# A change to a kernel

A Trainium2 kernel in raw Bass. Each change is traced through the code before it is run; then its result is given, and at the end why.

## The inputs

From the reference program:

~~~python
D_MODEL = 1024
BATCH = 1
SEQ = 128
DEPTH = 2
DEC_BATCH = 1
DEC_SEQ = 512
PAST_LEN = 128
GRID_W = 64
N_MIXERS = 2
N_REC_LAYERS = (DEPTH + 1) // 2
N_ATTN_LAYERS = DEPTH // 2
N_MOD = 6
EPS = 1e-6
NEG_INF = -1e30
REC_HEADS = 8
REC_DK = D_MODEL // REC_HEADS
REC_DV = D_MODEL // REC_HEADS
REC_CHUNK = 64
ATTN_HEADS = 16
ATTN_KV_HEADS = 4
ATTN_GROUPS = ATTN_HEADS // ATTN_KV_HEADS
HEAD_DIM = D_MODEL // ATTN_HEADS
WINDOW = 128
ATTN_SCALE = HEAD_DIM ** -0.5
ROPE_BASE = 10000.0
PEER_HEADS = 8
PEER_NKEYS = 128
PEER_EXPERTS = PEER_NKEYS * PEER_NKEYS
PEER_TOPK = 16
PEER_DQ = 256
PEER_DQ_HALF = PEER_DQ // 2
PEER_TOKEN_BLOCK = 128
kernel_name = 'hgrn2_swa_peer_diffusion_step'
_drawn_inputs = setup_inputs
def setup_inputs(seed: int = 0) -> dict:
    key = jax.random.key(seed)
    ks = jax.random.split(key, 23)
    D = D_MODEL
    nrm = lambda k, shape, s: jax.random.normal(k, shape, jnp.float32) * s
    return {
        'x_prompt': nrm(ks[0], (BATCH, SEQ, D), 1.0),
        'x_sample': nrm(ks[1], (DEC_BATCH, DEC_SEQ, D), 1.0),
        'c': nrm(ks[2], (DEC_BATCH, D), 1.0),
        'state_rec': nrm(ks[3], (DEC_BATCH, N_REC_LAYERS, 2, REC_HEADS, REC_DK, REC_DV), 0.5),
        'cache_k': nrm(ks[4], (DEC_BATCH, N_ATTN_LAYERS, PAST_LEN, ATTN_KV_HEADS, HEAD_DIM), 1.0),
        'cache_v': nrm(ks[5], (DEC_BATCH, N_ATTN_LAYERS, PAST_LEN, ATTN_KV_HEADS, HEAD_DIM), 1.0),
        'c_ctx': nrm(ks[6], (D,), 1.0),
        'norm_w': 1.0 + nrm(ks[7], (DEPTH, 2, D), 0.02),
        'ada_w': nrm(ks[8], (DEPTH, D, N_MOD * D), 0.5 * D ** -0.5),
        'ada_b': nrm(ks[9], (DEPTH, N_MOD * D), 0.02),
        'rec_w_in': nrm(ks[10], (N_REC_LAYERS, D, 5 * D), D ** -0.5),
        'rec_lb': nrm(ks[11], (N_REC_LAYERS, 2, REC_HEADS * REC_DK), 0.5),
        'rec_gn_w': 1.0 + nrm(ks[12], (N_REC_LAYERS, REC_DV), 0.02),
        'rec_w_out': nrm(ks[13], (N_REC_LAYERS, D, D), D ** -0.5),
        'attn_w_qkv': nrm(ks[14], (N_ATTN_LAYERS, D, (ATTN_HEADS + 2 * ATTN_KV_HEADS) * HEAD_DIM), D ** -0.5),
        'attn_qn_w': 1.0 + nrm(ks[15], (N_ATTN_LAYERS, HEAD_DIM), 0.02),
        'attn_kn_w': 1.0 + nrm(ks[16], (N_ATTN_LAYERS, HEAD_DIM), 0.02),
        'attn_sink': nrm(ks[17], (N_ATTN_LAYERS, ATTN_HEADS), 1.0),
        'attn_w_out': nrm(ks[18], (N_ATTN_LAYERS, ATTN_HEADS * HEAD_DIM, D), (ATTN_HEADS * HEAD_DIM) ** -0.5),
        'peer_w_q': nrm(ks[19], (DEPTH, D, PEER_HEADS * PEER_DQ), D ** -0.5),
        'peer_keys': nrm(ks[20], (DEPTH, PEER_HEADS, 2, PEER_NKEYS, PEER_DQ_HALF), PEER_DQ_HALF ** -0.5),
        'peer_u': nrm(ks[21], (DEPTH, PEER_EXPERTS, D), D ** -0.5),
        'peer_v': nrm(ks[22], (DEPTH, PEER_EXPERTS, D), PEER_HEADS ** -0.5),
    }
def setup_inputs(seed=0):
    import zlib
    import numpy as np
    out = dict(_drawn_inputs(seed))
    spreads = {}
    factors = {'state_rec': 8.0,
     'cache_k': 3.689,
     'cache_v': 2.963,
     'rec_gn_w': 8.0,
     'attn_qn_w': 8.0,
     'attn_sink': 64.0}
    for name, (base, spread) in spreads.items():
        noise = np.random.default_rng([zlib.crc32(name.encode()), seed]).standard_normal(out[name].shape)
        drawn = base * np.exp(spread * noise) if base else spread * noise
        out[name] = __import__('jax').numpy.asarray(drawn.astype(out[name].dtype))
    for name, factor in factors.items():
        out[name] = (out[name] * factor).astype(out[name].dtype)
    return out
~~~

## The kernel

This version passes the check below. Parts that the changes do not touch are left out, as marked.

~~~python
from contextlib import ExitStack
import numpy as np
import concourse.bass as bass
from concourse import mybir
P = 128
D = 1024
KD = D // P
CTX, LAT = 128, 512
T = CTX + LAT
NT = T // P
NMOD = 6
RH = 8
AH, AKV, HD = 16, 4, 64
HALFT = T // 2
BANK = 512
C0 = BANK - CTX
# ... lines 17 to 19 left out
PH, NK, TK = 8, 128, 16
# ... lines 21 to 26 left out
ACT = mybir.ActivationFunctionType
AX = mybir.AxisListType.X
# ... lines 29 to 77 stand in the diff
        self.nc, self.cst, self.modT, self.which = nc, cst, modT, which
        self.sq, self.hT, self.sum_ps = sq, hT, sum_ps
        self.rstd = ctx.enter_context(nc.sbuf_tensor("rstd" + tag, [P, T], F32))
        self.gain = ctx.enter_context(nc.sbuf_tensor("gain" + tag, [P, KD, 2], F32))
        self.squares = sem("norm_squares")
# ... lines 83 to 120 stand in the diff
        wst = ctx.enter_context(nc.sbuf_tensor("wo_st" + tag, [P, 4, KD, P], F32))
        ps = [ctx.enter_context(nc.psum_tensor(f"wo_ps{s}" + tag, [P, 2 * BANK], F32)) for s in range(2)]
        w_in = [sem(f"wo_in{s}") for s in range(4)]
        w_free, prod, psum_free = sem("wo_free"), sem("wo_prod"), sem("wo_psum_free")
        block = ctx.enter_context(nc.Block())
        @block.sync
        def _(sp):
            for m in range(KD):
                if m >= 4:
                    sp.wait_ge(prod, m - 3)
                sp.dma_start(wst[:, m % 4], w_out[m]).then_inc(w_in[m % 4], 16)
        @block.tensor
        def _(pe):
            for m in range(KD):
                pe.wait_ge(w_in[m % 4], 16 * (m // 4 + 1))
                if m >= 2:
                    pe.wait_ge(psum_free, m - 1)
                for k in range(KD):
                    for tok, col in segments():
                        last = nc.tensor.matmul(ps[m % 2][:, col], wst[:, m % 4, k, :], yT[:, k, tok],
                                                start=(k == 0), stop=(k == KD - 1))
                last.then_inc(prod, 1)
        @block.vector
        def _(dve):
            for m in range(KD):
                dve.wait_ge(prod, m + 1)
                for c, (tok, col) in enumerate(segments()):
                    last = nc.vector.scalar_tensor_tensor(cst.XT[:, m, tok], ps[m % 2][:, col],
                                                          modT[:, 2 * KD + m, c:c + 1], cst.XT[:, m, tok],
                                                          op0=ALU.mult, op1=ALU.add)
                last.then_inc(psum_free, 1)
def rec_mixer(nc, cst, modT, w_in_d, gn_in, masks_in, st_in, st_out, yT):
    Q_, FF_, FB_, G_, V_ = range(5)
    with nc.cleanup_on_exit(), ExitStack() as ctx:
        sb = lambda n, s, d=F32: ctx.enter_context(nc.sbuf_tensor(n, s, d))
        sem = lambda n: nc.alloc_semaphore(n)
        hT = sb("rec_hT", [P, KD, T])
        ms = sb("rec_ms", [P, RH, T])
        wst = sb("rec_wst", [P, 5, KD, P])
# ... lines 160 to 174 left out
        psA = [ctx.enter_context(nc.psum_tensor(f"rec_psA{s}", [P, 2 * BANK], F32)) for s in range(2)]
        psB = [ctx.enter_context(nc.psum_tensor(f"rec_psB{s}", [P, 2 * BANK], F32)) for s in range(2)]
        norm = Norm(nc, ctx, cst, "_rec", modT, 0, yT, hT, psA[0])
# ... lines 178 to 180 left out
        psa_read = sem("rec_psa_read")
# ... lines 182 to 193 left out
        seen = sem("rec_seen")
# ... lines 195 to 197 left out
        block = ctx.enter_context(nc.Block())
        @block.sync
        def _(sp):
            sp.dma_start(masks[:], masks_in).then_inc(small_in, 16)
            sp.dma_start(gn[:], gn_in).then_inc(small_in, 16)
            def head(h, first):
                for n in range(5):
                    if not first:
                        sp.wait_ge(proj, 5 * h + n - 4)
                    sp.dma_start(wst[:, n], w_in_d[h, n]).then_inc(wsem[n], 16)
# ... lines 208 to 220 left out
            store(RH - 1)
            sp.wait_ge(st_sv, 32 * RH)
# ... lines 223 to 230 stand in the diff
                if n == V_:
                    for t in range(NT):
                        for k in range(KD):
                            last = nc.tensor.matmul(ps[:, C0 + P * t:C0 + P * t + P], hT[:, k, P * t:P * t + P],
# ... lines 235 to 240 stand in the diff
                last.then_inc(proj, 1)
            def tiles(n, h, lhs, rhs, which=range(NT)):
                ps = psB[n % 2]
                for t in which:
                    a = slice(P * t, P * t + P)
                    last = nc.tensor.matmul(ps[:, C0 + P * t:C0 + P * t + P], lhs[:, a], rhs[:, a],
                                            start=True, stop=True)
                last.then_inc(full, 1)
            def head(h, s, nxt):
# ... lines 250 to 256 stand in the diff
                    if n == 0:
                        tiles(0, h, ksum, zz["q"])
                        continue
                    d, l = divmod(n - 1, LEVELS)
                    i = (n - 1) % 3
# ... lines 262 to 273 stand in the diff
                for d in range(2):
                    for j in range(4):
                        t = (0 if j == 3 else j + 1) if d == 0 else (0 if j == 3 else 4 - j)
# ... lines 277 to 282 stand in the diff
                for t in range(NT):
                    a, o = slice(P * t, P * t + P), psB[n % 2][:, C0 + P * t:C0 + P * t + P]
# ... lines 285 to 291 left out
                pe.wait_ge(osr, h + 1)
                for tok, col in segments():
# ... lines 294 to 300 stand in the diff
            head(RH - 2, 0, RH - 1)
# ... lines 302 to 309 stand in the diff
                for n in range(5):
                    act.wait_ge(proj, 5 * h + n + 1)
                    src = psA[n % 2][:, C0:C0 + T]
# ... lines 313 to 320 left out
                    act.drain().then_inc(psa_read, 1)
                act.sem_inc(zsem, 1)
            def squares(h):
                act.wait_ge(otr, h + 1)
                nc.scalar.activation(osq[:], oT[:], ACT.Square).then_inc(osr, 1)
# ... lines 326 to 337 left out
        def _(dve):
            norm.dve(dve)
            dve.sem_inc(zfree, 2)
            dve.sem_inc(psb_read, 2)
# ... lines 342 to 382 left out
            def head(h, s, last):
# ... lines 384 to 416 left out
                dve.sem_inc(psb_read, 1)
                dve.sem_inc(st_rdy, 1)
                dve.sem_inc(accr, 1)
# ... lines 420 to 424 left out
                dve.sem_inc(otr, 1)
                dve.sem_inc(psb_read, 1)
                dve.sem_inc(zfree, 1)
# ... lines 428 to 438 left out
            nc.vector.scalar_tensor_tensor(yT[:], yT[:], gn[:, 0:1], ms[:], op0=ALU.mult, op1=ALU.mult)
def peer_scores(nc, cst, modT, wqk, h_hi, h_lo, vals, idxs, tag):
    NS = 2 * PH
    with nc.cleanup_on_exit(), ExitStack() as ctx:
# ... lines 443 to 449 stand in the diff
        v8, i8 = sb("ps_v8", [P, NT, TK]), sb("ps_i8", [P, NT, TK], U32)
# ... lines 451 to 457 stand in the diff
        qfree, sfree = sem("ps_qfree"), sem("ps_sfree")
        seen = sem("ps_seen")
        split = sem("ps_split")
# ... lines 461 to 508 stand in the diff
                    n = 2 * i + s
                    act.wait_ge(qpr, n + 1)
                    nc.scalar.activation(qT[s][:], psA[s][:, C0:C0 + T], ACT.Copy)
                    act.drain()
                    act.sem_inc(qcp, 1)
                    act.sem_inc(qfree, 1)
                    act.wait_ge(spr, n + 1)
                    act.wait_ge(top, n + 1)
                    nc.scalar.activation(sc[s][:].rearrange("p t x -> p (t x)"), psB[s][:, C0:C0 + T], ACT.Copy)
                    act.drain()
                    act.sem_inc(scp, 1)
                    act.sem_inc(sfree, 1)
        @block.vector
        def _(dve):
            norm.dve(dve)
            dve.sem_inc(top, 2)
            dve.wait_ge(split, 1)
            nc.vector.tensor_tensor(h_lo[:], hT[:], h_hi[:], ALU.subtract)
            with dve.Fori(0, NS // 2) as i:
                for s in range(2):
                    n = 2 * i + s
                    dve.wait_ge(scp, n + 1)
                    dve.sem_inc(seen, 1)
# ... lines 532 to 541 left out
                    for t in range(NT):
                        nc.vector.max_index(i8[:, t, 8:16], v8[:, t, 8:16], sc2[:, t, :])
                    dve.drain()
# ... lines 545 to 551 stand in the diff
        sem = lambda n: nc.alloc_semaphore(n + tag)
# ... lines 553 to 557 left out
        eq = [sb(f"sl_eq{s}", [P, W, TK]) for s in range(2)]
# ... lines 559 to 581 stand in the diff
                nc.vector.tensor_tensor(cand[:], vt[:, 0:PH, :].unsqueeze(3).to_broadcast([P, PH, TK, TK]),
                                        vt[:, PH:, :].unsqueeze(2).to_broadcast([P, PH, TK, TK]), ALU.add)
# ... lines 584 to 599 left out
                dve.drain().then_inc(ex_in, 1)
# ... lines 601 to 617 left out
                dve.wait_ge(ex_out, t + 1)
# ... lines 619 to 622 left out
                nc.vector.tensor_tensor(row[:, 2, :].rearrange("p (h k) -> p h k", k=TK),
                                        row[:, 2, :].rearrange("p (h k) -> p h k", k=TK),
                                        den[:].unsqueeze(2).to_broadcast([P, PH, TK]), ALU.mult)
                dve.drain().then_inc(rows, 1)
                dve.wait_ge(trs, t + 1)
# ... lines 628 to 680 stand in the diff
            def rows(i, s, first):
# ... lines 682 to 688 stand in the diff
            for s in range(2):
                rows(0, s, True)
            with act.Fori(1, NBL // 2) as i:
                for s in range(2):
                    rows(i, s, False)
        @block.sync
        def _(sp):
            with sp.Fori(0, NBL // 2) as i:
                for s in range(2):
                    sp.wait_ge(blk, 2 * i + s + 1)
                    sp.dma_start(gates[:, ds(2 * i + s, 1)].rearrange("p o j t -> p (o j t)"),
                                 gs[s][:].rearrange("p j t -> p (j t)")).then_inc(sv[s], 16)
            for s in range(2):
                sp.wait_ge(sv[s], 16 * (NBL // 2))
def peer_experts(nc, cst, modT, uT, v, gates, h_hi, h_lo, tag):
    J, TB = 4, 32
    NG = NK // J
    with nc.cleanup_on_exit(), ExitStack() as ctx:
        sb = lambda n, s, d=F32: ctx.enter_context(nc.sbuf_tensor(n + tag, s, d))
        sem = lambda n: nc.alloc_semaphore(n + tag)
# ... lines 709 to 730 left out
        block = ctx.enter_context(nc.Block())
# ... lines 732 to 831 left out
        def _(dve):
# ... lines 833 to 853 left out
            def add_up(g, k):
                dve.wait_ge(vp, KD * g + k + 1)
                dst = facc[:, k, :].rearrange("p (a x) -> p a x", a=2)
                nc.vector.tensor_tensor(dst, psV[k % 2][:, :, 0:HALFT], dst, ALU.add).then_inc(vr, 1)
# ... lines 858 to 881 left out
            for k in range(KD):
                for c, tok in ((0, slice(0, CTX)), (1, slice(CTX, T))):
# ... lines 884 to 890 stand in the diff
        with ExitStack() as c1:
            vals = c1.enter_context(nc.sbuf_tensor("vals" + tag, [P, NT, 2 * PH, TK], F32))
# ... lines 893 to 899 stand in the diff
KC0 = 2 * P
KCOLS = 2 * P + LAT
def attn_project(nc, cst, modT, a, zT, ktp, vp):
    NZ = NQ + NKV
    with nc.cleanup_on_exit(), ExitStack() as ctx:
        sb = lambda n, s, d=F32: ctx.enter_context(nc.sbuf_tensor(n, s, d))
        sem = lambda n: nc.alloc_semaphore(n)
        hT = sb("ap_hT", [P, KD, T])
        wst = [sb(f"ap_wst{s}", [P, KD, P]) for s in range(2)]
# ... lines 909 to 914 left out
        gain = sb("ap_gain", [P, NZ])
        vctx = sb("ap_vctx", [P, AKV * HD])
        psA = [ctx.enter_context(nc.psum_tensor(f"ap_psA{s}", [P, 2 * BANK], F32)) for s in range(2)]
        psB = ctx.enter_context(nc.psum_tensor("ap_psB", [P, 2 * BANK], F32))
        psR = [ctx.enter_context(nc.psum_tensor(f"ap_psR{s}", [P, LAT], F32)) for s in range(2)]
        norm = Norm(nc, ctx, cst, "_ap", modT, 0, zT[:, 0:KD, :], hT, psA[0])
        w_in = [sem(f"ap_w_in{s}") for s in range(2)]
# ... lines 922 to 926 left out
        zc = sem("ap_zc")
# ... lines 928 to 937 left out
        block = ctx.enter_context(nc.Block())
        @block.sync
        def _(sp):
            for s in range(2):
                sp.dma_start(wst[s][:], a["wqk_att"][s]).then_inc(w_in[s], 16)
# ... lines 943 to 951 left out
            with sp.Fori(1, NZ // 2) as i:
                for s in range(2):
                    sp.wait_ge(pr, 2 * i + s - 1)
                    sp.dma_start(wst[s][:], a["wqk_att"][2 * i + s]).then_inc(w_in[s], 16)
            sp.wait_ge(outr, 1)
            sp.dma_start(a["new_k"], zT[:, NQ:NZ, 0:CTX]).then_inc(outs, 16)
# ... lines 958 to 960 left out
            sp.wait_ge(cache_in, 64 * NKV)
# ... lines 962 to 976 stand in the diff
                last.then_inc(pr, 1)
            def sums(n, s, first=False):
                pe.wait_ge(zc, n + 3)
# ... lines 980 to 984 left out
            def turned(n, s):
                pe.wait_ge(nz, n + 1)
# ... lines 987 to 999 stand in the diff
            turned(NZ - 2, 0)
            turned(NZ - 1, 1)
            pe.wait_ge(v_in, 16)
            for t in range(NT):
                for k in range(KD):
                    last = nc.tensor.matmul(values(t), hT[:, k, P * t:P * t + P], wv[:, k, :],
                                            start=(k == 0), stop=(k == KD - 1))
# ... lines 1007 to 1014 stand in the diff
                nc.scalar.activation(zT[:, ds(n, 1), :].rearrange("p o t -> p (o t)"), src, ACT.Copy)
                nc.scalar.activation(sqz[s][:], src, ACT.Square)
                act.drain().then_inc(zc, 1)
# ... lines 1018 to 1031 left out
        def _(dve):
# ... lines 1033 to 1036 left out
            dve.sem_inc(ro, 2)
# ... lines 1038 to 1084 left out
    NU = len(units)
# ... lines 1086 to 1091 left out
        sb = lambda n, s, d=F32: ctx.enter_context(nc.sbuf_tensor(n, s, d))
        sem = lambda n: nc.alloc_semaphore(n)
# ... lines 1094 to 1113 left out
        block = ctx.enter_context(nc.Block())
# ... lines 1115 to 1119 left out
        def _(sp):
            sp.dma_start(mask[:], a["win_mask"]).then_inc(c_in, 16)
            sp.dma_start(sink[:], a["sinks"]).then_inc(c_in, 16)
# ... lines 1123 to 1127 left out
                def score(v):
                    c, b, h = units[v]
                    pe.wait_ge(mr, NU * r + v + 1)
                    q, out = qs[c][:, P * b:P * b + P], psS[v % 4]
                    ks = keys(b)
                    if b == 0:
                        last = nc.tensor.matmul(out[:, 0:P], q, ktp[:, p, h, P:2 * P], start=True, stop=True)
                    else:
                        nc.tensor.matmul(out[:, 0:P], q, ktp[:, p, h, 0:P], start=True, stop=True)
                        n = len(ks) - 1
                        last = nc.tensor.matmul(out[:, P:P + n * P], q, ktp[:, p, h, P * ks[1]:P * ks[1] + n * P],
                                                start=True, stop=True)
                    last.then_inc(sf, 1)
# ... lines 1141 to 1237 left out
def program(nc, a, stage):
    with ExitStack() as ctx:
        sb = lambda n, s, d=F32: ctx.enter_context(nc.sbuf_tensor(n, s, d))
        cst = Const()
        cst.XT = sb("XT", [P, KD, T])
        cst.cond = sb("cond", [P, KD, 2])
        cst.ones = sb("ones", [P, P])
        cst.ident = sb("ident", [P, P])
        cst.normw = None
        normw = [sb(f"normw{l}", [P, 2, KD, 2]) for l in range(2)]
        cst.iota = sb("iota", [P, P])
        mods = [sb(f"modT{l}", [P, NMOD * KD, 2]) for l in range(2)]
        with ExitStack() as c1:
# ... lines 1251 to 1254 left out
            def _(sp):
                sp.dma_start(cst.cond[:], a["cond"]).then_inc(ld, 16)
                sp.dma_start(cst.XT[:], a["xT"]).then_inc(ld, 16)
                sp.dma_start(cst.ident[:], a["ident"]).then_inc(ld, 16)
                for l in range(2):
                    sp.dma_start(normw[l][:], a["normw"][l]).then_inc(ld, 16)
                sp.dma_start(cst.iota[:], a["iota"]).then_inc(ld, 16)
                sp.wait_ge(ld, 96)
            @block.scalar
            def _(act):
                act.wait_ge(ld, 96)
                nc.scalar.activation(cst.cond[:], cst.cond[:], ACT.Silu).then_inc(sil, 1)
                act.wait_ge(sil, 1)
            @block.vector
# ... lines 1269 to 1276 stand in the diff
            rec_mixer(nc, cst, mods[0], a["rec_w_in"], a["rec_gn"], a["masks"], a["state"], a["new_state"], yT)
# ... lines 1278 to 1284 stand in the diff
                zT = c1.enter_context(nc.sbuf_tensor("zT", [P, NQ + NKV, T], F32))
                ktp = c1.enter_context(nc.sbuf_tensor("ktp", [P, NKV, 2, KCOLS], F32))
                vp = c1.enter_context(nc.sbuf_tensor("vp", [P, NKV, 2, NT + 1, P], F32))
                attn_project(nc, cst, mods[1], a, zT, ktp, vp)
                yT = c1.enter_context(nc.sbuf_tensor("yTa", [P, KD, T], F32))
# ... lines 1290 to 1292 left out
        with ExitStack() as c1:
# ... lines 1294 to 1296 left out
            def _(sp):
                sp.dma_start(a["yT"], cst.XT[:]).then_inc(sv, 16)
                sp.wait_ge(sv, 16)
# ... lines 1300 to 1309 left out
def attention_constants():
    p, t = np.arange(P), np.arange(LAT)
    nf, grid = HD // 4, 64
    e, part = p % 32, (p % HD) // 32
# ... lines 1314 to 1328 left out
def kernel(**inputs):
# ... lines 1330 to 1332 left out
    L = x["ada_w"].shape[0]
    f = np.ascontiguousarray
    tok = np.concatenate([x["x_prompt"][0], x["x_sample"][0]], 0)
    cond = np.stack([x["c_ctx"], x["c"][0]], -1)
    arr = {
        "xT": f(tok.reshape(T, KD, P).transpose(2, 1, 0)),
# ... lines 1339 to 1345 stand in the diff
        "masks": level_masks(),
        "state": f(x["state_rec"][0, 0]),
        "rec_w_out": f(x["rec_w_out"][0].reshape(KD, P, KD, P).transpose(2, 1, 0, 3)),
    }
    if STAGE >= 2:
        arr["iota"] = f(np.broadcast_to(np.arange(P, dtype=np.float32), (P, P)))
        wq = x["peer_w_q"].reshape(L, KD, P, PH, 2, P).transpose(0, 4, 3, 2, 1, 5)
        keys = x["peer_keys"].transpose(0, 2, 1, 4, 3)[:, :, :, :, None, :]
# ... lines 1354 to 1385 left out
~~~

## The check

Each version is built for the chip and then run in the instruction-level simulator with its race detector on. The run must end, and the outputs must be finite and agree with the reference within bounds. A version can fail by a data race, a semaphore race, a deadlock, NaN or inf, wrong values, a read of memory that it has not written, or a refusal by the build. The simulator fills memory that was never written with NaN and refuses most reads of bytes that still belong to an earlier tile. The race detector takes semaphore waits and drains, with what follows from them, as order. Queue order serves between TensorE's matmuls and transposes, except in the row-tile case below; on another engine it does not order a compute instruction's write after an earlier compute instruction's read, whatever the distance. It also counts as data races, when nothing orders them, two engines on one PSUM bank and 32-partition quadrant, reads included; two matmuls from different row tiles of one tiling mode into one bank and quadrant; and two Pool instructions in which different Q7 cores both read or both write the same 16 partitions, the cores being counted from each operand's start partition. A wait on an engine's compute instruction covers its earlier compute instructions. Most reads of SBUF or PSUM bytes last written under another tensor's name are refused, padding included.

## Change 1, to the kernel above

~~~diff
--- before.py
+++ after.py
@@ -29,49 +29,77 @@
 ds = bass.ds
 def segments():
     return ((slice(0, CTX), slice(C0, BANK)), (slice(CTX, T), slice(BANK, BANK + LAT)))
+class Modulation:
+    PIECES = NMOD * D // 512
+    def __init__(self, nc, ctx, cst, ada_w, adab_in, modT, tag):
+        sb = lambda n, s: ctx.enter_context(nc.sbuf_tensor(n + tag, s, F32))
+        sem = lambda n: nc.alloc_semaphore(n + tag)
+        self.nc, self.cst, self.ada_w, self.adab_in, self.modT = nc, cst, ada_w, adab_in, modT
+        self.wst = [sb(f"ada_wst{s}", [P, KD, 512]) for s in range(2)]
+        self.rows = [sb(f"ada_rows{s}", [2, 512]) for s in range(2)]
+        self.adab = sb("ada_bias", [P, NMOD * KD, 2])
+        self.ps_rows = ctx.enter_context(nc.psum_tensor("ada_psr" + tag, [2, 512], F32))
+        self.ps_cols = ctx.enter_context(nc.psum_tensor("ada_psc" + tag, [P, 4, 2], F32))
+        self.w_in = [sem(f"ada_w_in{s}") for s in range(2)]
+        self.b_in = sem("ada_b_in")
+        self.rowp = sem("ada_rowp")
+        self.rowc = sem("ada_rowc")
+        self.colp = sem("ada_colp")
+        self.colr = sem("ada_colr")
+    def start(self, sp):
+        sp.dma_start(self.adab[:], self.adab_in).then_inc(self.b_in, 16)
+    def sp(self, sp, n, s):
+        sp.wait_ge(self.rowp, n + 1)
+        sp.dma_start(self.wst[s][:], self.ada_w[n]).then_inc(self.w_in[s], 16)
+    def pe(self, pe, rnd, n, s):
+        nc = self.nc
+        pe.wait_ge(self.w_in[s], 16 * rnd + 16)
+        for k in range(KD):
+            last = nc.tensor.matmul(self.ps_rows[:], self.cst.cond[:, k, :], self.wst[s][:, k, :],
+                                    start=(k == 0), stop=(k == KD - 1))
+        last.then_inc(self.rowp, 1)
+        pe.wait_ge(self.rowc, n + 1)
+        pe.wait_ge(self.colr, n + 1)
+        for m in range(4):
+            last = nc.tensor.matmul(self.ps_cols[:, m, :], self.rows[s][:, P * m:P * m + P],
+                                    self.cst.ident[0:2, 0:2], start=True, stop=True)
+        last.then_inc(self.colp, 1)
+    def act(self, act, n, s):
+        act.wait_ge(self.rowp, n + 3)
+        self.nc.scalar.activation(self.rows[s][:], self.ps_rows[:], ACT.Copy).then_inc(self.rowc, 1)
+    def dve(self, dve, n):
+        dve.wait_ge(self.colp, n + 1)
+        at = ds(4 * n, 4)
+        self.nc.vector.tensor_tensor(self.modT[:, at, :], self.ps_cols[:], self.adab[:, at, :],
+                                     ALU.add).then_inc(self.colr, 1)
 def modulation(nc, cst, ada_w, adab_in, modT, tag):
     with nc.cleanup_on_exit(), ExitStack() as ctx:
-        sb = lambda n, s, d=F32: ctx.enter_context(nc.sbuf_tensor(n + tag, s, d))
-        sem = lambda n: nc.alloc_semaphore(n + tag)
-        wst = sb("ada_wst", [P, 2, 4, KD, P])
-        adab = sb("ada_bias", [P, NMOD * KD, 2])
-        ps = [ctx.enter_context(nc.psum_tensor(f"ada_ps{s}" + tag, [P, 4, 2], F32)) for s in range(2)]
-        w_in = [sem(f"ada_w_in{s}") for s in range(2)]
-        w_free = sem("ada_w_free")
-        b_in = sem("ada_b_in")
-        prod = sem("ada_prod")
-        psum_free = sem("ada_psum_free")
+        mod = Modulation(nc, ctx, cst, ada_w, adab_in, modT, tag)
         block = ctx.enter_context(nc.Block())
         @block.sync
         def _(sp):
-            sp.dma_start(adab[:], adab_in).then_inc(b_in, 16)
-            with sp.Fori(0, 6) as i:
+            mod.start(sp)
+            with sp.Fori(0, mod.PIECES // 2) as i:
                 for s in range(2):
-                    sp.wait_ge(w_free, 2 * i + s + 1)
-                    sp.dma_start(wst[:, s], ada_w[2 * i + s]).then_inc(w_in[s], 16)
+                    mod.sp(sp, 2 * i + s, s)
         @block.tensor
         def _(pe):
-            pe.sem_inc(w_free, 2)
-            with pe.Fori(0, 6) as i:
+            pe.sem_inc(mod.rowp, 2)
+            with pe.Fori(0, mod.PIECES // 2) as i:
                 for s in range(2):
-                    pe.wait_ge(w_in[s], 16 * i + 16)
-                    pe.wait_ge(psum_free, 2 * i + s + 1)
-                    for m in range(4):
-                        for k in range(KD):
-                            last = nc.tensor.matmul(ps[s][:, m, :], wst[:, s, m, k, :], cst.cond[:, k, :],
-                                                    start=(k == 0), stop=(k == KD - 1))
-                    last.then_inc(prod, 1)
-                    pe.wait_ge(prod, 2 * i + s + 1)
-                    pe.sem_inc(w_free, 1)
+                    mod.pe(pe, i, 2 * i + s, s)
+        @block.scalar
+        def _(act):
+            with act.Fori(0, mod.PIECES // 2) as i:
+                for s in range(2):
+                    mod.act(act, 2 * i + s, s)
         @block.vector
         def _(dve):
-            dve.sem_inc(psum_free, 2)
-            dve.wait_ge(b_in, 16)
-            with dve.Fori(0, 6) as i:
+            dve.sem_inc(mod.colr, 1)
+            dve.wait_ge(mod.b_in, 16)
+            with dve.Fori(0, mod.PIECES // 2) as i:
                 for s in range(2):
-                    dve.wait_ge(prod, 2 * i + s + 1)
-                    at = ds(8 * i + 4 * s, 4)
-                    nc.vector.tensor_tensor(modT[:, at, :], ps[s][:], adab[:, at, :], ALU.add).then_inc(psum_free, 1)
+                    mod.dve(dve, 2 * i + s)
 class Norm:
     def __init__(self, nc, ctx, cst, tag, modT, which, sq, hT, sum_ps):
         sem = lambda n: nc.alloc_semaphore(n + tag)
@@ -83,38 +111,42 @@
         self.sums = sem("norm_sums")
         self.inv = sem("norm_inv")
         self.root = sem("norm_root")
+        self.scaled = sem("norm_scaled")
         self.ready = sem("norm_ready")
     def act(self, act):
         nc = self.nc
-        nc.scalar.activation(self.sq[:], self.cst.XT[:], ACT.Square).then_inc(self.squares, 1)
+        for k in range(KD):
+            nc.scalar.activation(self.sq[:, k], self.cst.XT[:, k], ACT.Square).then_inc(self.squares, 1)
         act.wait_ge(self.inv, 1)
         nc.scalar.activation(self.rstd[:], self.rstd[:], ACT.Sqrt).then_inc(self.root, 1)
+        shift = self.modT[:, 3 * self.which * KD:3 * self.which * KD + KD, :]
+        for k in range(KD):
+            act.wait_ge(self.scaled, k + 1)
+            for c, tok in ((0, slice(0, CTX)), (1, slice(CTX, T))):
+                nc.scalar.activation(self.hT[:, k, tok], self.hT[:, k, tok], ACT.Identity, bias=shift[:, k, c:c + 1])
+            act.drain().then_inc(self.ready, 1)
     def pe(self, pe):
         nc = self.nc
-        pe.wait_ge(self.squares, 1)
-        for tok, col in segments():
-            for k in range(KD):
+        for k in range(KD):
+            pe.wait_ge(self.squares, k + 1)
+            for tok, col in segments():
                 last = nc.tensor.matmul(self.sum_ps[:, col], self.cst.ones[:], self.sq[:, k, tok],
                                         start=(k == 0), stop=(k == KD - 1))
         last.then_inc(self.sums, 1)
     def dve(self, dve):
-        nc, n0 = self.nc, 3 * self.which * KD
-        shift, scale = self.modT[:, n0:n0 + KD, :], self.modT[:, n0 + KD:n0 + 2 * KD, :]
-        nc.vector.scalar_tensor_tensor(self.gain[:], scale, 1.0, self.cst.normw[:, self.which],
-                                       op0=ALU.add, op1=ALU.mult)
+        nc, n0 = self.nc, (3 * self.which + 1) * KD
+        nc.vector.scalar_tensor_tensor(self.gain[:], self.modT[:, n0:n0 + KD, :], 1.0,
+                                       self.cst.normw[:, self.which], op0=ALU.add, op1=ALU.mult)
         dve.wait_ge(self.sums, 1)
         nc.vector.tensor_scalar(self.rstd[:], self.sum_ps[:, C0:C0 + T], 1.0 / D, EPS, ALU.mult, ALU.add)
         dve.drain()
         nc.vector.reciprocal(self.rstd[:], self.rstd[:]).then_inc(self.inv, 1)
         dve.wait_ge(self.root, 1)
-        nc.vector.tensor_tensor(self.hT[:], self.cst.XT[:],
-                                self.rstd[:].unsqueeze(1).to_broadcast([P, KD, T]), ALU.mult)
-        dve.drain()
         for k in range(KD):
             for c, tok in ((0, slice(0, CTX)), (1, slice(CTX, T))):
-                last = nc.vector.tensor_scalar(self.hT[:, k, tok], self.hT[:, k, tok], self.gain[:, k, c:c + 1],
-                                               shift[:, k, c:c + 1], ALU.mult, ALU.add)
-        dve.drain().then_inc(self.ready, 1)
+                nc.vector.scalar_tensor_tensor(self.hT[:, k, tok], self.cst.XT[:, k, tok], self.gain[:, k, c:c + 1],
+                                               self.rstd[:, tok], op0=ALU.mult, op1=ALU.mult)
+            dve.drain().then_inc(self.scaled, 1)
 def out_projection(nc, cst, w_out, yT, modT, tag):
     with nc.cleanup_on_exit(), ExitStack() as ctx:
         sem = lambda n: nc.alloc_semaphore(n + tag)
@@ -223,8 +255,7 @@
         @block.tensor
         def _(pe):
             norm.pe(pe)
-            pe.wait_ge(norm.ready, 1)
-            def project(h, n):
+            def project(h, n, first=False):
                 pe.wait_ge(wsem[n], 16 * h + 16)
                 pe.wait_ge(psa_read, 5 * h + max(n, 1))
                 ps = psA[n % 2]
@@ -235,6 +266,8 @@
                                                     wst[:, n, k, :], start=(k == 0), stop=(k == KD - 1))
                 else:
                     for k in range(KD):
+                        if first:
+                            pe.wait_ge(norm.ready, k + 1)
                         for tok, col in segments():
                             last = nc.tensor.matmul(ps[:, col], wst[:, n, k, :], hT[:, k, tok],
                                                     start=(k == 0), stop=(k == KD - 1))
@@ -250,7 +283,7 @@
                 zz = z[s]
                 todo = [0, 1, 2, 3, 4] if nxt is not None else []
                 for n in range(15):
-                    if n % 3 == 0 and todo:
+                    if n in (4, 9) and todo:
                         project(nxt, todo.pop(0))
                     pe.wait_ge(psb_read, NB * h + n + 1)
                     pe.wait_ge(lvl, 15 * h + n + 1)
@@ -262,12 +295,16 @@
                     tiles(n, h, zz[f"k{d}"] if l == 0 else kl[i], ql[i])
                 for d in range(2):
                     n = TR0 + d
+                    if d == 1 and todo:
+                        project(nxt, todo.pop(0))
                     pe.wait_ge(psb_read, NB * h + n + 1)
                     pe.wait_ge(accr, 3 * h + d + 1)
                     for t in range(NT):
                         last = nc.tensor.transpose(psB[n % 2][:, C0 + P * t:C0 + P * t + P],
                                                    kf[d][:, P * t:P * t + P], cst.ident[:])
                     last.then_inc(full, 1)
+                if todo:
+                    project(nxt, todo.pop(0))
                 n = UU
                 pe.wait_ge(psb_read, NB * h + n + 1)
                 pe.wait_ge(ktr, 2 * h + 2)
@@ -277,6 +314,8 @@
                         last = nc.tensor.matmul(psB[n % 2][:, BANK * d + P * j:BANK * d + P * j + P],
                                                 kt[d][:, t, :], zz["v"][:, P * t:P * t + P], start=True, stop=True)
                 last.then_inc(full, 1)
+                if todo:
+                    project(nxt, todo.pop(0))
                 n = OO
                 pe.wait_ge(psb_read, NB * h + n + 1)
                 pe.wait_ge(accr, 3 * h + 3)
@@ -294,7 +333,7 @@
                     last = nc.tensor.matmul(psB[n % 2][:, col], cst.ones[:], osq[:, tok], start=True, stop=True)
                 last.then_inc(full, 1)
             for n in range(5):
-                project(0, n)
+                project(0, n, n == 0)
             with pe.Fori(0, RH // 2 - 1) as i:
                 head(2 * i, 0, 2 * i + 1)
                 head(2 * i + 1, 1, 2 * i + 2)
@@ -302,8 +341,8 @@
             head(RH - 1, 1, None)
         @block.scalar
         def _(act):
+            act.sem_inc(psa_read, 1)
             norm.act(act)
-            act.sem_inc(psa_read, 1)
             def evacuate(h, s):
                 zz = z[s]
                 act.wait_ge(zfree, h + 1)
@@ -443,7 +482,7 @@
         sb = lambda n, s, d=F32: ctx.enter_context(nc.sbuf_tensor(n + tag, s, d))
         sem = lambda n: nc.alloc_semaphore(n + tag)
         hT, sq = sb("ps_hT", [P, KD, T]), sb("ps_sq", [P, KD, T])
-        wst = [sb(f"ps_wst{s}", [P, KD + 1, P]) for s in range(2)]
+        wst = [sb(f"ps_wst{s}", [P, KD + 1, P]) for s in range(4)]
         qT = [sb(f"ps_qT{s}", [P, T]) for s in range(2)]
         sc = [sb(f"ps_sc{s}", [P, NT, P]) for s in range(2)]
         sc2 = sb("ps_sc2", [P, NT, P])
@@ -451,7 +490,7 @@
         psA = [ctx.enter_context(nc.psum_tensor(f"ps_psA{s}" + tag, [P, 2 * BANK], F32)) for s in range(2)]
         psB = [ctx.enter_context(nc.psum_tensor(f"ps_psB{s}" + tag, [P, 2 * BANK], F32)) for s in range(2)]
         norm = Norm(nc, ctx, cst, "_ps" + tag, modT, 1, sq, hT, psA[0])
-        w_in = [sem(f"ps_w_in{s}") for s in range(2)]
+        w_in = [sem(f"ps_w_in{s}") for s in range(4)]
         qpr, qcp = sem("ps_qpr"), sem("ps_qcp")
         spr, scp = sem("ps_spr"), sem("ps_scp")
         top = sem("ps_top")
@@ -461,48 +500,48 @@
         block = ctx.enter_context(nc.Block())
         @block.sync
         def _(sp):
-            for s in range(2):
+            for s in range(4):
                 sp.dma_start(wst[s][:], wqk[s]).then_inc(w_in[s], 16)
-            with sp.Fori(1, NS // 2) as i:
-                for s in range(2):
-                    sp.wait_ge(spr, 2 * i + s - 1)
-                    sp.dma_start(wst[s][:], wqk[2 * i + s]).then_inc(w_in[s], 16)
+            with sp.Fori(1, NS // 4) as i:
+                for s in range(4):
+                    sp.wait_ge(spr, 4 * i + s - 3)
+                    sp.dma_start(wst[s][:], wqk[4 * i + s]).then_inc(w_in[s], 16)
         @block.tensor
         def _(pe):
             norm.pe(pe)
-            pe.wait_ge(norm.ready, 1)
-            def query(i, s):
-                n = 2 * i + s
+            def query(i, s, first=False):
+                n = 4 * i + s
                 pe.wait_ge(w_in[s], 16 * i + 16)
                 pe.wait_ge(qfree, n + 1)
                 for k in range(KD):
+                    if first:
+                        pe.wait_ge(norm.ready, k + 1)
                     for tok, col in segments():
-                        last = nc.tensor.matmul(psA[s][:, col], wst[s][:, k, :], hT[:, k, tok],
+                        last = nc.tensor.matmul(psA[s % 2][:, col], wst[s][:, k, :], hT[:, k, tok],
                                                 start=(k == 0), stop=(k == KD - 1))
                 last.then_inc(qpr, 1)
             def score(i, s):
-                n = 2 * i + s
+                n = 4 * i + s
                 pe.wait_ge(qcp, n + 1)
                 pe.wait_ge(sfree, n + 1)
                 for t in range(NT):
-                    last = nc.tensor.matmul(psB[s][:, C0 + P * t:C0 + P * t + P], qT[s][:, P * t:P * t + P],
+                    last = nc.tensor.matmul(psB[s % 2][:, C0 + P * t:C0 + P * t + P], qT[s % 2][:, P * t:P * t + P],
                                             wst[s][:, KD, :], start=True, stop=True)
                 last.then_inc(spr, 1)
-            query(0, 0)
-            query(0, 1)
-            with pe.Fori(0, NS // 2 - 1) as i:
-                score(i, 0)
-                query(i + 1, 0)
-                score(i, 1)
-                query(i + 1, 1)
-            score(NS // 2 - 1, 0)
-            score(NS // 2 - 1, 1)
+            query(0, 0, True)
+            with pe.Fori(0, NS // 4 - 1) as i:
+                for s in range(4):
+                    query(i + (s + 1) // 4, (s + 1) % 4)
+                    score(i, s)
+            for s in range(4):
+                if s < 3:
+                    query(NS // 4 - 1, s + 1)
+                score(NS // 4 - 1, s)
         @block.scalar
         def _(act):
-            norm.act(act)
             act.sem_inc(qfree, 2)
             act.sem_inc(sfree, 2)
-            act.wait_ge(norm.ready, 1)
+            norm.act(act)
             nc.scalar.activation(h_hi[:], hT[:], ACT.Copy).then_inc(split, 1)
             with act.Fori(0, NS // 2) as i:
                 for s in range(2):
@@ -545,7 +584,7 @@
                     nc.vector.tensor_copy(vals[:, :, ds(n, 1), :].rearrange("p t a k -> p t (a k)"), v8[:])
                     nc.vector.tensor_copy(idxs[:, :, ds(n, 1), :].rearrange("p t a k -> p t (a k)"), i8[:])
                     dve.drain()
-def peer_select(nc, cst, vals, idxs, picks, tag):
+def peer_select(nc, cst, vals, idxs, picks, tag, ada=None):
     W = PH * TK
     with nc.cleanup_on_exit(), ExitStack() as ctx:
         sb = lambda n, s, d=F32: ctx.enter_context(nc.sbuf_tensor(n + tag, s, d))
@@ -559,23 +598,53 @@
         row = sb("sl_row", [P, 3, W])
         den = sb("sl_den", [P, PH])
         ps = ctx.enter_context(nc.psum_tensor("sl_ps" + tag, [P, 3, W], F32))
-        ex_in, ex_out, rows, trs, seen = (sem(n) for n in ("sl_ex_in", "sl_ex_out", "sl_rows", "sl_trs", "sl_seen"))
+        ex_in, ex_out = sem("sl_ex_in"), sem("sl_ex_out")
+        rows = sem("sl_rows")
+        trs = sem("sl_trs")
+        seen = sem("sl_seen")
+        mod = Modulation(nc, ctx, cst, *ada, tag) if ada else None
         block = ctx.enter_context(nc.Block())
+        if mod:
+            @block.sync
+            def _(sp):
+                mod.start(sp)
+                with sp.Fori(0, mod.PIECES // 2) as i:
+                    for s in range(2):
+                        mod.sp(sp, 2 * i + s, s)
         @block.scalar
         def _(act):
+            if mod:
+                for s in range(2):
+                    mod.act(act, s, s)
             with act.Fori(0, NT) as t:
+                if mod:
+                    for s in range(2):
+                        mod.act(act, 2 * t + 2 + s, s)
                 act.wait_ge(ex_in, t + 1)
                 nc.scalar.activation(row[:, 2, :], row[:, 2, :], ACT.Exp).then_inc(ex_out, 1)
         @block.tensor
         def _(pe):
+            if mod:
+                pe.sem_inc(mod.rowp, 2)
+                for s in range(2):
+                    mod.pe(pe, 0, s, s)
             with pe.Fori(0, NT) as t:
+                if mod:
+                    for s in range(2):
+                        mod.pe(pe, t + 1, 2 * t + 2 + s, s)
                 pe.wait_ge(rows, t + 1)
                 for j in range(3):
                     last = nc.tensor.transpose(ps[:, j, :], row[:, j, :], cst.ident[:])
                 last.then_inc(trs, 1)
         @block.vector
         def _(dve):
+            if mod:
+                dve.sem_inc(mod.colr, 1)
+                dve.wait_ge(mod.b_in, 16)
             with dve.Fori(0, NT) as t:
+                if mod:
+                    mod.dve(dve, 2 * t)
+                    mod.dve(dve, 2 * t + 1)
                 nc.vector.tensor_copy(vt[:], vals[:, ds(t, 1)].rearrange("p o a k -> p (o a) k"))
                 nc.vector.tensor_copy(it[:], idxs[:, ds(t, 1)].rearrange("p o a k -> p (o a) k"))
                 dve.drain()
@@ -628,53 +697,63 @@
                 dve.sem_inc(seen, 1)
                 nc.vector.tensor_copy(picks[:, :, ds(P * t, P)], ps[:])
                 dve.drain()
+            if mod:
+                mod.dve(dve, 2 * NT)
+                mod.dve(dve, 2 * NT + 1)
 def peer_gates(nc, cst, picks, gates, tag):
-    TB = 32
-    RING = 4
+    TB, TU, TI = 32, 16, 8
+    NBL, NU = T // TB, T // TU
     with nc.cleanup_on_exit(), ExitStack() as ctx:
-        sb = lambda n, s, d=F32: ctx.enter_context(nc.sbuf_tensor(n + tag, s, d))
+        sb = lambda n, s, d=BF16: ctx.enter_context(nc.sbuf_tensor(n + tag, s, d))
         sem = lambda n: nc.alloc_semaphore(n + tag)
-        pk = [sb(f"gt_pk{s}", [P, 3, TB]) for s in range(2)]
-        oh1 = [sb(f"gt_oh1{r}", [P, 4, NK]) for r in range(RING)]
-        oh2 = [sb(f"gt_oh2{r}", [P, 4, NK]) for r in range(RING)]
-        gs = [sb(f"gt_gs{s}", [P, NK, TB]) for s in range(2)]
-        ps = [ctx.enter_context(nc.psum_tensor(f"gt_ps{q}" + tag, [P, 8, NK], F32)) for q in range(4)]
+        keyrow = sb("gt_keyrow", [P, NK, TI])
+        pk = sb("gt_pk", [P, 4, T])
+        oh1 = [sb(f"gt_oh1{r}", [P, TU // TI, NK, TI]) for r in range(2)]
+        oh2 = sb("gt_oh2", [P, TU // TI, NK, TI])
+        ohh = [sb(f"gt_ohh{r}", [P, TU // TI, NK, TI]) for r in range(2)]
+        ohl = [sb(f"gt_ohl{r}", [P, TU // TI, NK, TI]) for r in range(2)]
+        gs = [sb(f"gt_gs{s}", [P, NK, TB], F32) for s in range(2)]
+        ps = [ctx.enter_context(nc.psum_tensor(f"gt_ps{q}" + tag, [P, TI, NK], F32)) for q in range(4)]
         oh = sem("gt_oh")
         mm = sem("gt_mm")
         ev = sem("gt_ev")
         blk = sem("gt_blk")
         sv = [sem(f"gt_sv{s}") for s in range(2)]
         block = ctx.enter_context(nc.Block())
-        NBL = T // TB
         @block.vector
         def _(dve):
-            with dve.Fori(0, NBL // 2) as i:
-                for s in range(2):
-                    nc.vector.tensor_copy(pk[s][:], picks[:, :, ds(2 * TB * i + TB * s, TB)])
+            nc.vector.tensor_copy(keyrow[:], cst.iota[:].unsqueeze(2).to_broadcast([P, NK, TI]))
+            nc.vector.tensor_copy(pk[:, 0:3], picks[:])
+            dve.drain()
+            nc.vector.tensor_tensor(pk[:, 3], picks[:, 2], pk[:, 2], ALU.subtract)
+            dve.drain()
+            keys = keyrow[:].unsqueeze(1).to_broadcast([P, TU // TI, NK, TI])
+            with dve.Fori(0, NU // 2) as i:
+                for r in range(2):
+                    n = 2 * i + r
+                    part = [pk[:, j, ds(2 * TU * i + TU * r, TU)].rearrange("p (g x) -> p g x", x=TI).unsqueeze(2)
+                            .to_broadcast([P, TU // TI, NK, TI]) for j in range(4)]
+                    nc.vector.tensor_tensor(oh2[:], part[1], keys, ALU.is_equal)
+                    dve.wait_ge(mm, n + 1)
+                    nc.vector.tensor_tensor(oh1[r][:], part[0], keys, ALU.is_equal)
                     dve.drain()
-                    for q in range(TB // 4):
-                        r = q % RING
-                        dve.wait_ge(mm, 8 * (2 * i + s) + q + 1)
-                        for x in range(4):
-                            t = 4 * q + x
-                            nc.vector.tensor_scalar(oh1[r][:, x, :], cst.iota[:], pk[s][:, 0, t:t + 1], None, ALU.is_equal)
-                            nc.vector.tensor_scalar(oh2[r][:, x, :], cst.iota[:], pk[s][:, 1, t:t + 1],
-                                                    pk[s][:, 2, t:t + 1], ALU.is_equal, ALU.mult)
-                        dve.drain().then_inc(oh, 1)
+                    nc.vector.tensor_tensor(ohh[r][:], oh2[:], part[2], ALU.mult)
+                    nc.vector.tensor_tensor(ohl[r][:], oh2[:], part[3], ALU.mult)
+                    dve.drain().then_inc(oh, 1)
         @block.tensor
         def _(pe):
-            pe.sem_inc(mm, RING)
-            with pe.Fori(0, NBL // 2) as i:
-                for s in range(2):
-                    for q in range(TB // 4):
-                        n = 8 * (2 * i + s) + q
-                        pe.wait_ge(oh, n + 1)
-                        if q % 2 == 0:
-                            pe.wait_ge(ev, 4 * (2 * i + s) + q // 2 + 1)
-                        for x in range(4):
-                            last = nc.tensor.matmul(ps[q // 2][:, 4 * (q % 2) + x, :], oh1[q % RING][:, x, :],
-                                                    oh2[q % RING][:, x, :], start=True, stop=True)
-                        last.then_inc(mm, 1)
+            pe.sem_inc(mm, 2)
+            with pe.Fori(0, NU // 2) as i:
+                for r in range(2):
+                    n = 2 * i + r
+                    pe.wait_ge(oh, n + 1)
+                    for g in range(TU // TI):
+                        pe.wait_ge(ev, 2 * n + g + 1)
+                        for x in range(TI):
+                            o = ps[2 * r + g][:, x, :]
+                            nc.tensor.matmul(o, oh1[r][:, g, :, x], ohh[r][:, g, :, x], start=True, stop=False)
+                            last = nc.tensor.matmul(o, oh1[r][:, g, :, x], ohl[r][:, g, :, x], start=False, stop=True)
+                    last.then_inc(mm, 1)
         @block.scalar
         def _(act):
             act.sem_inc(ev, 4)
@@ -682,7 +761,8 @@
                 if not first:
                     act.wait_ge(sv[s], 16 * i)
                 for q in range(4):
-                    act.wait_ge(mm, 8 * (2 * i + s) + 2 * q + 2 + RING)
+                    if q % 2 == 0:
+                        act.wait_ge(mm, 2 * (2 * i + s) + q // 2 + 3)
                     nc.scalar.activation(gs[s][:, :, 8 * q:8 * q + 8].rearrange("p j t -> p t j"), ps[q][:],
                                          ACT.Copy).then_inc(ev, 1)
                 act.drain().then_inc(blk, 1)
@@ -884,7 +964,7 @@
                     nc.vector.scalar_tensor_tensor(cst.XT[:, k, tok], facc[:, k, tok], modT[:, 5 * KD + k, c:c + 1],
                                                    cst.XT[:, k, tok], op0=ALU.mult, op1=ALU.add)
             dve.drain()
-def peer(nc, cst, modT, wqk, uT, v, gates, tag):
+def peer(nc, cst, modT, wqk, uT, v, gates, tag, ada=None):
     with ExitStack() as ctx:
         h_hi = ctx.enter_context(nc.sbuf_tensor("h_hi" + tag, [P, KD, T], BF16))
         h_lo = ctx.enter_context(nc.sbuf_tensor("h_lo" + tag, [P, KD, T], BF16))
@@ -893,7 +973,7 @@
             idxs = c1.enter_context(nc.sbuf_tensor("idxs" + tag, [P, NT, 2 * PH, TK], F32))
             picks = c1.enter_context(nc.sbuf_tensor("picks" + tag, [P, 3, T], F32))
             peer_scores(nc, cst, modT, wqk, h_hi, h_lo, vals, idxs, tag)
-            peer_select(nc, cst, vals, idxs, picks, tag)
+            peer_select(nc, cst, vals, idxs, picks, tag, ada)
             peer_gates(nc, cst, picks, gates, tag)
         peer_experts(nc, cst, modT, uT, v, gates, h_hi, h_lo, tag)
 NQ, NKV = AH * HD // P, AKV * HD // P
@@ -962,15 +1042,14 @@
         @block.tensor
         def _(pe):
             norm.pe(pe)
-            pe.wait_ge(norm.ready, 1)
             pe.wait_ge(c_in, 80)
-            def project(n, s):
-                rnd = n // 2 if isinstance(n, int) else None
-                pe.wait_ge(w_in[s], 16 * rnd + 16)
-                proj_rest(n, s)
-            def proj_rest(n, s):
+            def project(i, s, first=False):
+                n = 2 * i + s
+                pe.wait_ge(w_in[s], 16 * i + 16)
                 pe.wait_ge(zc, n + 1)
                 for k in range(KD):
+                    if first:
+                        pe.wait_ge(norm.ready, k + 1)
                     for tok, col in segments():
                         last = nc.tensor.matmul(psA[s][:, col], wst[s][:, k, :], hT[:, k, tok],
                                                 start=(k == 0), stop=(k == KD - 1))
@@ -987,13 +1066,12 @@
                 pe.wait_ge(ro, n + 1)
                 nc.tensor.matmul(psR[s][:], rot[:], zT[:, ds(n, 1), CTX:T].rearrange("p o t -> p (o t)"),
                                  start=True, stop=True).then_inc(tn, 1)
-            project(0, 0)
-            project(1, 1)
+            project(0, 0, True)
+            project(0, 1)
             sums(0, 0, True)
             with pe.Fori(1, NZ // 2) as i:
                 for s in range(2):
-                    pe.wait_ge(w_in[s], 16 * i + 16)
-                    proj_rest(2 * i + s, s)
+                    project(i, s)
                     sums(2 * i + s - 1, 1 - s)
                     turned(2 * i + s - 2, s)
             sums(NZ - 1, 1)
@@ -1007,8 +1085,8 @@
             last.then_inc(vpr, 1)
         @block.scalar
         def _(act):
+            act.sem_inc(zc, 2)
             norm.act(act)
-            act.sem_inc(zc, 2)
             def take(n, s):
                 act.wait_ge(pr, n + 1)
                 src = psA[s][:, C0:C0 + T]
@@ -1269,8 +1347,7 @@
             def _(dve):
                 nc.vector.memset(cst.ones[:], 1.0)
                 dve.drain()
-        for l in range(2 if stage > 2 else 1):
-            modulation(nc, cst, a["ada_w"][l], a["ada_b"][l], mods[l], f"_{l}")
+        modulation(nc, cst, a["ada_w"][0], a["ada_b"][0], mods[0], "_0")
         cst.normw = normw[0]
         with ExitStack() as c1:
             yT = c1.enter_context(nc.sbuf_tensor("yT", [P, KD, T], F32))
@@ -1278,7 +1355,8 @@
             out_projection(nc, cst, a["rec_w_out"], yT, mods[0], "_rec")
         if stage >= 2:
             gates = nc.dram_tensor("gates", [P, T // 32, NK, 32], F32, kind="Internal").ap()
-            peer(nc, cst, mods[0], a["wqk"][0], a["uT"][0], a["v"][0], gates, "_p0")
+            peer(nc, cst, mods[0], a["wqk"][0], a["uT"][0], a["v"][0], gates, "_p0",
+                 (a["ada_w"][1], a["ada_b"][1], mods[1]))
         if stage >= 3:
             cst.normw = normw[1]
             with ExitStack() as c1:
@@ -1339,7 +1417,7 @@
         "cond": f(cond.reshape(KD, P, 2).transpose(1, 0, 2)),
         "ident": np.eye(P, dtype=np.float32),
         "normw": f(np.repeat(x["norm_w"].reshape(L, 2, KD, P).transpose(0, 3, 1, 2)[..., None], 2, -1)),
-        "ada_w": f(x["ada_w"].reshape(L, KD, P, 12, 4, P).transpose(0, 3, 2, 4, 1, 5)),
+        "ada_w": f(x["ada_w"].reshape(L, KD, P, 12, 512).transpose(0, 3, 2, 1, 4)),
         "ada_b": f(np.repeat(x["ada_b"].reshape(L, NMOD * KD, P).transpose(0, 2, 1)[..., None], 2, -1)),
         "rec_w_in": f(x["rec_w_in"][0].reshape(KD, P, 5, RH, P)[:, :, [0, 1, 2, 4, 3]].transpose(3, 2, 1, 0, 4)),
         "rec_gn": f(x["rec_gn_w"].reshape(P, 1)),
~~~

### Trace

1. The diff in order.
- `Modulation`: two `ada_wst` slots of [P,8,512], two `ada_rows` of [2,512], banks `ada_psr` and `ada_psc`, semaphores `w_in`, `b_in`, `rowp`, `rowc`, `colp`, `colr`. `modulation()` wraps it.
- `Norm`: squares per k, new `scaled`, shift moved to ScalarE, `ready` now counts to 8.
- `rec_mixer`: waits `ready` per k, projections move to other places, `psa_read` is seeded earlier.
- `peer_scores`: four `ps_wst` slots, query one piece ahead, seeds moved.
- `peer_select`: optional `ada`, with a `Modulation` threaded through all its engines.
- `peer_gates`: bf16 one-hots, units of 16 tokens, hi/lo products.
- `peer`, `attn_project`, `program` and the `ada_w` layout follow.

2. Modulation arithmetic. `PIECES` is 12. `ada_w` becomes [L,12,P,KD,512], so `ada_w[n]` matches `wst[s]`. `ps_rows` is 2 partitions by 512 fp32, one bank exactly. `rows[s][:, P*m:P*m+P]` as stationary with `ident[0:2,0:2]` gives [128,2], which is `modT` column 4n+m. Piece 11 ends at column 47, the last of 48. VectorE takes one PSUM input, `ps_cols`, and one SBUF input. All legal.

3. Modulation buffers.
- Can `wst[0]` be overwritten early at n=2? `sp` waits `rowp` >= 3: seed 2 plus piece 0's matmuls. Closed.
- Can `rows[0]` be overwritten at n=2 while piece 0's column matmuls read it? `act` waits `rowp` >= 5, incremented by piece 2's row matmuls, which follow piece 0's column matmuls on TensorE. Closed.
- `ps_rows` for piece n follows `pe.wait_ge(self.rowc, n + 1)` of the piece before. `ps_cols` for piece n waits `colr` >= n+1, where the seed is 1, so VectorE must have finished pieces 0..n-1.

4. Standalone `modulation`. In its loop VectorE only waits `colp` and adds. Piece 0 needs `colr` 1 (seed); piece 1 needs 2, after VectorE's piece 0; piece 11 needs 12, after piece 10. ScalarE's wait `rowp` >= n+3 is met by row matmuls that TensorE issues before it waits for `rowc`. This block drains forward with no cycle.

5. `Norm`. Squares k reaches `squares` k+1 before TensorE reads `sq[:, k]`. `start` is at k=0 for both segments, and those lie in different banks (columns 384..511 and 512..1023), so the interleaved accumulation groups do not clear each other's bits. VectorE writes `hT[:, k]`, drains and increments `scaled`; ScalarE waits k+1, adds the shift in place, drains and increments `ready`. gain*XT*rstd + shift is the old formula. `gain` is read after `dve.drain()` has passed. `modT` is now read by ScalarE in a later block; `out_projection` already hands `cst.XT` from VectorE to ScalarE over a block end in the same manner, its last write carrying only `then_inc`.

6. First reader of `hT` in `rec_mixer`. Does `project(0,0,True)` write `psA[0]` while VectorE still reads the sums there? It waits `ready` >= 1, which follows `scaled` 1, which follows the `rstd` read of `sum_ps`. Closed. Later projections come after `ready` 8. In `head` the five projections fall at n=4, n=9, before TR1, before UU and before OO: five pops. Projection 4 asks for `psa_read` 5h+4 before OO, still ahead of the squares that depend on OO; the old code also asked for it before OO. ScalarE's order there is in left-out lines.

7. `peer_scores`. Refill of `wst[s]` at i=1 waits `spr` >= s+1, the score of piece s. Closed. `qT[s%2]` for piece n is written after `qpr` n+1; query n is issued after score n-2, the old reader. Trips: three rounds of query(4i+s+1), score(4i+s), then the tail queries 13, 14, 15 and scores 12..15. Sixteen of each. `psA[0]` for query 2 waits `qfree` 3. Closed.

8. `peer_select`, piece schedule. TensorE: pieces 0 and 1, then in trip t pieces 2t+2 and 2t+3, then `pe.wait_ge(rows, t + 1)` and the transposes with `last.then_inc(trs, 1)`. ScalarE: 0, 1, then 2t+2, 2t+3, then Exp. VectorE: in trip t pieces 2t and 2t+1, then selection, and after the loop 10 and 11. The totals are 12 each. Is the two-piece lead of TensorE affordable with one `ps_cols` buffer?

9. By hand, `colr` starting at 1.
- Piece 0: needs 1, passes. `colp` = 1; VectorE's trip 0 runs `mod.dve(0)`, `colr` = 2.
- Piece 1: needs 2, passes. VectorE runs `mod.dve(1)`, `colr` = 3.
- TensorE trip 0, piece 2: needs 3, passes. `colp` = 3.
- Piece 3: row matmuls issue, `rowp` = 6; ScalarE's `act` for n=3 waits 6 and passes, `rowc` = 4. TensorE then meets `pe.wait_ge(self.colr, n + 1)` with n=3: it needs 4 and `colr` is 3.
- The fourth unit comes only from VectorE's piece 2, `mod.dve(dve, 2 * t)` at t=1.

10. Can VectorE reach t=1? In trip 0 it goes on: ScalarE has passed pieces 2 and 3 and takes `ex_in` 1, giving `ex_out` 1; VectorE makes `rows` 1. Then `dve.wait_ge(trs, t + 1)` asks for `trs` >= 1. `trs` is incremented only after TensorE's transposes of trip 0, which stand behind `mod.pe` for piece 3. So TensorE waits for `colr` 4 from VectorE's trip 1, and VectorE waits for `trs` 1 from TensorE's trip 0. The sync queue cannot help: its pieces wait only on `rowp`. The cycle is closed on every schedule.

11. Is this path taken? `program` passes `(a["ada_w"][1], a["ada_b"][1], mods[1])` to `peer` at `stage >= 2`, which hands `ada` to `peer_select`. Yes for the full network.

12. `peer_gates`, briefly. Four [P,8,128] fp32 tensors fill all 8 banks. The one-hots take 7 x 4 KiB, and `gs` stays 32 KiB. Key indices up to 127 are exact in bf16, hi plus lo holds the weight to about 16 bits. Unit n releases `oh1[n%2]` through `mm` >= n+1 with seed 2; ScalarE's q even waits 2(2i+s)+q/2+3, unit n finished. `ev` is 2n+g+1 with seed 4. Nothing wrong there.

13. `attn_project`: `zc` seeded before `norm.act`, round numbers i agree with the loads. No cycle is added.

14. Weighing. Norm, scores and gates close on their waits, and no operand stands out as illegal. The certain fault is the circular wait in `peer_select`'s first trip, `colr` stuck at 3 against 4 and `trs` at 0 against 1. It comes after the recurrent mixer and score stages, which trace clean, so the forecast is a hang.

Verdict before the run: it deadlocks (chance of passing: 3 in 100).

### Result

The version deadlocked.

~~~text
DeadlockException: Deadlock detected!
simulate(): machine quiescent with 28 timeline(s) still parked — deadlock:
  Core 0: PE waits for DVE, DVE waits for PE.
  The program has branches, so an instruction said to be still to come may never run.
  Core 0: PE is stuck at I-3677 (Matmult, kernel.py:64): ada_colr_p0 (Sem113) is 3 and must be >= 4. DVE I-3701 (TensorTensor, kernel.py:73) adds 1 on each pass of its loop, and DVE is stuck in that loop at I-3807; 3 more instructions would a
~~~

## Trying a fix

Steps 9 and 10 found it. PE's I-3677 is piece 3's wait, `ada_colr_p0` 3 against 4; DVE's I-3701 is the repeating addition, and I-3807, where DVE stands, is likely `trs`. The cut tail adds nothing. VectorE must take piece 2t+2 in trip t, before selection.

~~~diff
--- before.py
+++ after.py
@@ -642,8 +642,9 @@
                 dve.sem_inc(mod.colr, 1)
                 dve.wait_ge(mod.b_in, 16)
+                mod.dve(dve, 0)
             with dve.Fori(0, NT) as t:
                 if mod:
-                    mod.dve(dve, 2 * t)
                     mod.dve(dve, 2 * t + 1)
+                    mod.dve(dve, 2 * t + 2)
                 nc.vector.tensor_copy(vt[:], vals[:, ds(t, 1)].rearrange("p o a k -> p (o a) k"))
                 nc.vector.tensor_copy(it[:], idxs[:, ds(t, 1)].rearrange("p o a k -> p (o a) k"))
@@ -699,5 +700,4 @@
                 dve.drain()
             if mod:
-                mod.dve(dve, 2 * NT)
                 mod.dve(dve, 2 * NT + 1)
 def peer_gates(nc, cst, picks, gates, tag):
~~~

VectorE now takes piece 0 ahead of the loop, 2t+1 and 2t+2 in trip t, and 11 afterwards: twelve in all. Piece 2t+3 needs `colr` 2t+4, which the seed and pieces 0 to 2t+2 supply before selection. No buffer or semaphore is added. The remaining risk is a fault in `peer_gates` or `attn_project`, which the stopped run never reached; their printed counts close. Chance of passing: 82 in 100.

The patched version passed the check.

The pass confirms the cure: the twelve pieces and the later stages run to the end in the simulator; the patched version was not run on a chip. The cause says VectorE must take piece 2t+2 "before selection", but any place ahead of `dve.wait_ge(trs, t + 1)` would do. With the patch, selection in trip t waits for that piece's product. Trimming TensorE's and ScalarE's lead together was another place to mend.

## Why change 1 failed

The deciding rule is in the code: neither in-order queue can pass a wait whose only increment lies behind the other's wait. Before the change, layer 1's modulation ran in a block of its own, whose queues held no `trs` wait. A chip would hang as well, since the Trainium skill ("Debugging Trainium Hangs") lists unsatisfiable semaphore waits as a cause of hangs.

The trace in hindsight. The forecast of a hang was right, by the right cause; steps 9 and 10 decided it.

Step 12 is false in "Unit n releases `oh1[n%2]` through `mm` >= n+1": with seed 2, unit n's matmuls raise `mm` to n+3, and n+1 marks unit n-2 finished. The reuse is still ordered.

Step 10's "VectorE makes `rows` 1" rests partly on left-out lines; the message, with VectorE stuck inside the loop, fits it. Step 6's ScalarE order also rested on left-out lines. The patched version's pass settles the doubts closed in steps 5 to 7, 12 and 13, as far as the simulator goes.

To carry over. When a producer and consumer are threaded into the loops of two queues that already wait on each other, write out which pieces each handles before its wait in each trip, and check that the seed plus the pieces the consumer handles before its wait covers the count the producer needs before its own.
